# Two-block language-model forward pass with RWKV, gated linear and sparse attention

A Trainium2 kernel in Tile, and a series of changes to it. Each change is traced through the code, then its result is given.

The kernel runs two blocks over 256 tokens of width 2048: a pooling and RWKV-style block with a feed-forward part, then a block that joins gated linear attention with sparse attention. Most weights arrive in `raw` tiles through `nc.sync.dma_start`; `stream` splits each one that it handles into a rounded F32R part made by the Scalar engine and a remainder made by the Vector engine or GpSimd, and three matmuls per product accumulate in PSUM. PSUM is divided into four `acc`, two `fr` and two `ch` tiles, each `[128, 512]` F32 and therefore one bank. `rwkv_front` is a generator that prepares one 128-channel group in three stages, and `rwkv_chain` and `rwkv_post` consume its tiles. Semaphores and slot reuse are derived from the accesses to each tile, and `after` adds `NoSync` edges that only fix the order of chosen TensorE instructions.

## The inputs

The reference program's inputs, by name, type and shape:

~~~text
x: float32 [1, 256, 2048]
p: float32 [1, 1, 256, 256]
attn_norm: float32 [1, 2048]
w_in: float32 [1, 2048, 4384]
mu_shift: float32 [1, 3360]
w_vres_dn: float32 [0, 2048, 32]
mu_vres: float32 [0, 32]
v0: float32 [0, 1024]
v_up: float32 [0, 32, 1024]
pool_w: float32 [1, 4, 256, 256]
pool_scale: float32 [1, 1024]
w0: float32 [1, 1024]
w_up: float32 [1, 64, 1024]
a0: float32 [1, 1024]
a_up: float32 [1, 64, 1024]
g_up: float32 [1, 160, 1024]
k_k: float32 [1, 1024]
k_a: float32 [1, 1024]
r_k: float32 [1, 16, 64]
gn_g: float32 [1, 1024]
gn_b: float32 [1, 1024]
w_out: float32 [1, 2048, 2048]
mlp_norm: float32 [1, 2048]
w_ffn_up: float32 [1, 2048, 8192]
w_ffn_down: float32 [1, 8192, 2048]
ple_norm: float32 [1, 2048]
w_ple_gate: float32 [1, 2048, 2048]
w_ple_proj: float32 [1, 256, 2048]
final_norm: float32 [2048]
attn_norm_g_2: float32 [1, 2048]
w_in_2: float32 [1, 2048, 5672]
gla_conv_w_2: float32 [1, 4, 2048]
gla_gate_w2_2: float32 [1, 16, 512]
gla_gate_b_2: float32 [1, 512]
gla_norm_g_2: float32 [1, 256]
nsa_q_norm_g_2: float32 [1, 128]
nsa_kc_norm_g_2: float32 [1, 128]
nsa_ks_norm_g_2: float32 [1, 128]
nsa_kw_norm_g_2: float32 [1, 128]
cmp_k_pos_2: float32 [1, 32, 128]
cmp_k_w1_2: float32 [1, 4096, 128]
cmp_k_w2_2: float32 [1, 128, 128]
cmp_v_pos_2: float32 [1, 32, 128]
cmp_v_w1_2: float32 [1, 4096, 128]
cmp_v_w2_2: float32 [1, 128, 128]
w_out_2: float32 [1, 2048, 2048]
ffn_norm_g_2: float32 [1, 2048]
w_gate_2: float32 [1, 2048, 5632]
w_up_2: float32 [1, 2048, 5632]
w_down_2: float32 [1, 5632, 2048]
~~~

## The kernel

This version passes the check below. Parts that the changes do not touch are left out, as marked.

~~~python
import math
from contextlib import ExitStack
from functools import partial
import numpy as np
import concourse.bass as bass
import concourse.tile as tile
from concourse import mybir
F32 = mybir.dt.float32
F32R = mybir.dt.float32r
I32 = mybir.dt.int32
U8 = mybir.dt.uint8
AF = mybir.ActivationFunctionType
ALU = mybir.AluOpType
AX = mybir.AxisListType
PSUM = bass.MemoryType.PSUM
DRAM = bass.MemoryType.DRAM
T = 256
D = 2048
EPS = 1e-6
GN_EPS = 64e-5
KAPPA = math.exp(-0.5)
NEG = -1e30
def _constants():
# ... lines 24 to 29 left out
    reset = np.tile((np.arange(T) % 64 != 0).astype(f), (128, 1))
# ... lines 31 to 36 left out
    return {
        "ident": ident, "same": same, "center": ident - same / 64, "scores": scores, "rows32": rows, "reset": reset,
        "inv": np.tile(inv, (128, 1)), "causal": causal, "cmp_ok": cmp_ok,
        "halves": (0.5 * ((i[:, None] % 32 == np.arange(30)) & (i[:, None] < 64))).astype(f), "ones": np.ones((128, 1), f),
    }
CONST = _constants()
LEVELS = (1, 2, 4, 8, 16, 32, 64)
def _masks():
    i = np.arange(128)
    s, t = i[:, None], i[None, :]
    out = []
    for m in LEVELS:
        out.append((s // (2 * m) == t // (2 * m)) & (s // m % 2 == 0) & (t // m % 2 == 1))
    return np.concatenate([x.astype(np.float32) for x in out], axis=1)
GLA_MASKS = _masks()
COLS = {}
_PARAMS = [
# ... lines 54 to 62 left out
NCOL = _off
COFF = {}
# ... lines 65 to 68 left out
NCONST = _off
def lay_a(w, nt):
    k, n = w.shape
    full = np.zeros((k, nt * 128), np.float32) if nt * 128 != n else w
    if nt * 128 != n:
        full[:, :n] = w
    return np.ascontiguousarray(full.reshape(k // 1024, 8, 128, nt, 128).transpose(3, 0, 2, 1, 4))
def lay_b(w):
    k, n = w.shape
    return np.ascontiguousarray(w.reshape(k // 256, 2, 128, n // 512, 512).transpose(3, 0, 2, 1, 4))
def col(v):
    v = np.asarray(v).reshape(-1)
    return v.reshape(-1, 128).T
def arrays_of(inputs):
# ... lines 83 to 85 left out
    w = g["w_in"][0]
    zpad = np.zeros((D, 96), f)
    o = 1024
    parts = [w[:, o + 3072:o + 3200], w[:, o + 3200:o + 3328], np.concatenate([w[:, o + 3328:o + 3360], zpad], 1)]
    for j in range(8):
        for q in range(3):
            parts.append(w[:, o + q * 1024 + j * 128:o + q * 1024 + (j + 1) * 128])
    parts.append(w[:, :1024])
    a = {}
    a["xT"] = np.ascontiguousarray(x.T.reshape(4, 4, 128, T).transpose(0, 2, 1, 3))
    a["x"] = np.ascontiguousarray(x)
    a["w_in"] = lay_a(np.concatenate(parts, 1), 35)
    lora = np.zeros((8, 128, 384), f)
    lora[:, :64, :128] = g["w_up"][0].reshape(64, 8, 128).transpose(1, 0, 2)
    lora[:, 64:, :128] = g["a_up"][0].reshape(64, 8, 128).transpose(1, 0, 2)
    lora[:, :, 128:256] = g["g_up"][0][:128].reshape(128, 8, 128).transpose(1, 0, 2)
    lora[:, :32, 256:384] = g["g_up"][0][128:].reshape(32, 8, 128).transpose(1, 0, 2)
    a["lora"] = lora
    a["pool_w"] = np.ascontiguousarray(g["pool_w"][0].reshape(4, 2, 128, 256).transpose(0, 2, 1, 3))
    a["w_out"] = lay_b(g["w_out"][0])
    a["w_ffn_up"] = lay_b(g["w_ffn_up"][0])
    a["w_ffn_down"] = lay_b(g["w_ffn_down"][0])
    a["w_ple_gate"] = lay_b(g["w_ple_gate"][0])
    a["w_ple_proj"] = lay_b(g["w_ple_proj"][0])
    a["pT"] = np.ascontiguousarray(g["p"][0, 0].T.reshape(2, 128, T).transpose(1, 0, 2))
    a["final_norm"] = np.ascontiguousarray(g["final_norm"].reshape(1, D))
    v = g["w_in_2"][0]
    z16 = np.zeros((D, 16), f)
    z72 = np.zeros((D, 72), f)
    special = np.concatenate([v[:, 2048:2064], z16, v[:, 5648:5672], z72], 1)
    a["w_in_2a"] = lay_a(np.concatenate([special, v[:, 4112:4624], v[:, :2048]], 1), 21)
# ... lines 117 to 142 left out
def row(ap):
    return bass.AP(tensor=ap.tensor, offset=ap.offset, ap=[[0, 128], [1, ap.shape[-1]]])
class Kern:
    def __init__(self, tc, es, I):
        self.tc, self.nc, self.I, self.es = tc, tc.nc, I, es
        P = self.pool
# ... lines 149 to 154 left out
        self.acc = P("acc", 4, PSUM)
        self.fr = P("fr", 2, PSUM)
        self.ch = P("ch", 2, PSUM)
        self.late = None
        self.pre = []
        self.turn, self.share = 0, 0
    def pool(self, name, bufs, space=None, es=None):
        kw = {"space": space} if space is not None else {}
        return (es or self.es).enter_context(self.tc.tile_pool(name=name, bufs=bufs, **kw))
    def c(self, name):
        o, n = COFF[name]
        return self.cst[:, o:o + n]
    def p(self, name, j=0, n=1):
        o, _ = COLS[name]
        return self.cols[:, o + j:o + j + n]
    def rsqrt(self, pool, out, x, p0=0):
        nc = self.nc
        shape = [p0 + x.shape[0]] + list(x.shape[1:])
        t = pool.tile(shape, I32, name="rq_t", tag="rq_t" + str(shape), bufs=1)[p0:]
        b = pool.tile(shape, F32, name="rq_b", tag="rq_b" + str(shape), bufs=1)[p0:]
        y = out
        nc.vector.tensor_scalar(t, x.bitcast(I32), 1, None, op0=ALU.logical_shift_right)
        nc.vector.tensor_scalar(y.bitcast(I32), t, -1.0, float(0x5f3759df), op0=ALU.mult, op1=ALU.add)
        for _ in range(3):
            nc.vector.tensor_mul(b, y, y)
            nc.vector.scalar_tensor_tensor(b, b, -0.5, x, ALU.mult, ALU.mult)
            nc.vector.scalar_tensor_tensor(y, b, 1.5, y, ALU.add, ALU.mult)
    def head_rsqrt_sums(self, psum, pool, sq, same, guard):
        tag = "fr" if psum is self.fr else "ch"
        ps = psum.tile([128, 512], F32, name=tag, tag=tag)
        for t in range(2):
            self.mm(ps[:, 2 * t:2 * t + 2], sq[:, t * 128:(t + 1) * 128], same[:, ::64])
        r = pool.tile([128, 2, 2], F32, name="hr", tag="hr")
        m = pool.tile([128, 2, 2], F32, name="hm", tag="hm")
        guard(m, ps[:, :4].rearrange("p (t h) -> p t h", t=2))
        self.rsqrt(pool, r, m)
        return r
    def head_rsqrt_rows(self, psum, pool, r):
        nc = self.nc
        x = pool.tile([128, 2, 2, 64], F32, name="hx", tag="hx")
        nc.vector.tensor_copy(x, r.unsqueeze(3).to_broadcast([128, 2, 2, 64]))
        tag = "fr" if psum is self.fr else "ch"
        ps = psum.tile([128, 512], F32, name=tag, tag=tag)
        for t in range(2):
            nc.tensor.transpose(ps[:, t * 128:t * 128 + 128], x[:, t].rearrange("p h c -> p (h c)"), self.c("ident"))
        return ps[:, :T]
    def load(self, src, n=1024):
        r = self.raw.tile([128, 1024], F32, name="r", tag="r")[:, :n]
        self.nc.sync.dma_start(r, src)
        return r
    def stream(self, src):
        nc = self.nc
        r = self.pre.pop(0) if self.pre else self.load(src)
        h = self.hi.tile([128, 1024], F32R, name="h", tag="h")
        nc.scalar.copy(h, r)
        l = self.lo.tile([128, 1024], F32R, name="l", tag="l")
        self.turn += 1
        eng = nc.gpsimd if self.share and self.turn % self.share == 0 else nc.vector
        eng.tensor_sub(l, r, h.bitcast(F32))
        return h, l
    def split(self, hi, lo, src):
        self.nc.scalar.copy(hi, src)
        self.nc.vector.tensor_sub(lo, src, hi.bitcast(F32))
    def gemm_a(self, w, i, act, o=None):
        nc = self.nc
        if o is None:
            o = self.acc.tile([128, 512], F32, name="acc", tag="acc")[:, :T]
        n = len(act)
        k = 0
        for half in range(n // 8):
            h, l = self.stream(w[i, half].rearrange("p k n -> p (k n)"))
            for q in range(8):
                wh, wl = h[:, q * 128:(q + 1) * 128], l[:, q * 128:(q + 1) * 128]
                xh, xl = act[k]
                nc.tensor.matmul(o, wh, xh, start=k == 0, stop=False)
                nc.tensor.matmul(o, wh, xl, start=False, stop=False)
                nc.tensor.matmul(o, wl, xh, start=False, stop=k == n - 1)
                k += 1
        return o
    def act_pair(self):
        return [self.big.tile([128, 16, T], F32R, name="x" + p, tag="x" + p) for p in "hl"]
    def act_tiles(self):
        return [[x[:, k] for k in range(16)] for x in self.act_pair()]
    def quart_tile(self, part, dtype=F32):
        return self.quart.tile([128, 4, T], dtype, name="q" + part, tag="q" + part)
    def half_tiles(self, parts=2):
        out = [], []
        for _ in range(parts):
            for side, part in zip(out, "hl"):
                q = self.quart_tile(part, F32R)
                side += [q[:, k] for k in range(4)]
        return out
    def rstd_cols(self, pool, ss, n, eps):
        m = pool.tile(list(ss.shape), F32, name="ms", tag="ms", bufs=2)
        self.nc.vector.tensor_scalar(m, ss, 1.0 / n, eps, ALU.mult, ALU.add)
        r = pool.tile(list(ss.shape), F32, name="rs", tag="rs", bufs=2)
        self.rsqrt(pool, r, m)
        return r
    def rstd_rows(self, pool, r, ps=None):
        nc = self.nc
        ps = self.fr.tile([128, 512], F32, name="fr", tag="fr")
        for t in range(2):
            nc.tensor.transpose(ps[:, t * 128:(t + 1) * 128], r[:, t:t + 1].to_broadcast([128, 128]), self.c("ident"))
        rb = pool.tile([128, T], F32, name="rb", tag="rb")
        nc.vector.tensor_copy(rb, ps[:, :T])
        return rb
    def block1_in(self):
# ... lines 262 to 264 left out
        self.cols = self.const.tile([128, NCOL], F32, name="cols")
        self.cst = self.const.tile([128, NCONST], F32, name="cst")
        nc.scalar.dma_start(self.cols, I["cols"])
        raws = []
        zero = self.fp.tile([128, 512], F32, name="zero", tag="BKh")
        nc.vector.memset(zero, 0.0)
        warm = self.ch.tile([128, 512], F32, name="ch", tag="ch")
# ... lines 272 to 285 left out
    def block1_stats(self):
# ... lines 287 to 289 left out
        for q, r in enumerate(self.raws):
            sq = self.quart_tile("l")
            nc.scalar.activation(sq, r, AF.Square)
            part = self.fp.tile([128, T], F32, name="part", tag=("kk", "sq", "k2", "rkk")[q])
# ... lines 294 to 298 left out
        ps = self.fr.tile([128, 512], F32, name="fr", tag="fr")
# ... lines 300 to 303 left out
    def shifted(self, pool, ps, mu, tag, out=None, bufs=2):
        nc = self.nc
        z = pool.tile([128, T + 1], F32, name="z", tag="z_" + tag, bufs=bufs)
        F = self.fp
        nc.gpsimd.memset(z[:, 0:1], 0.0)
        nc.vector.tensor_mul(z[:, 1:], ps, self.rb)
        d = F.tile([128, T], F32, name="d", tag="zd")
        nc.gpsimd.tensor_sub(d, z[:, :T], z[:, 1:])
        if out is None:
            out = z[:, 1:]
        nc.vector.scalar_tensor_tensor(out, d, mu, z[:, 1:], ALU.mult, ALU.add)
        return out
    def mm(self, out, lhsT, rhs, start=True, stop=True):
        self.nc.tensor.matmul(out, lhsT, rhs, start=start, stop=stop)
    def first_tiles(self, w, n, act):
        nc = self.nc
        out = [self.acc.tile([128, 512], F32, name="acc", tag="acc")[:, :T] for _ in range(n)]
# ... lines 321 to 331 left out
    def rwkv_lora(self, act):
        nc, w = self.nc, self.I["w_in"]
        L = self.lp
# ... lines 335 to 339 left out
        for q in range(2):
            z = self.shifted(L, first[1 + q], self.p("mu_g", q), f"g{q}", bufs=1)
            nc.scalar.activation(z, z, AF.Tanh, scale=0.5)
            nc.vector.tensor_scalar(z, z, 0.5, 0.5, ALU.mult, ALU.add)
            sg.append(z)
        self.wa, self.sg = wa, sg
        h = self.const.tile([128, 24], F32, name="negs")
        nc.vector.tensor_scalar_mul(h[:, 0:8], self.p("w0", 0, 8), 0.5)
        nc.vector.tensor_scalar_mul(h[:, 8:16], self.p("a0", 0, 8), 0.5)
        nc.vector.tensor_scalar(h[:, 16:24], self.p("k_a", 0, 8), -1.0, 1.0, ALU.mult, ALU.add)
        self.h_w0, self.h_a0, self.omka = h[:, 0:8], h[:, 8:16], h[:, 16:24]
    def rwkv_front(self, j, act):
        nc, w = self.nc, self.I["w_in"]
        F, S = self.fp, self.store
        lora = F.tile([128, 128], F32, name="lora", tag="lora", bufs=2)
        nc.scalar.dma_start(lora, self.I["lora"][j, :, :128])
        def tmp(tag, shape=(128, T), bufs=1, pool=F):
            return pool.tile(list(shape), F32, name=tag, tag=tag, bufs=bufs)
        if j in (3, 4):
            x = self.quart_tile("h").rearrange("p k t -> p (k t)")
            AR = x[:, :512].rearrange("p (c x t) -> p c x t", c=4, x=2)
            BKt = x[:, 512:].rearrange("p (c t) -> p c t", c=4)
            G = self.quart_tile("l").rearrange("p k t -> p (k t)").rearrange("p (h c t) -> p h c t", h=2, c=4)
        else:
            AR = S.tile([128, 4, 2, 64], F32, name="AR", tag="AR", bufs=4)
            G = S.tile([128, 2, 4, 128], F32, name="G", tag="G", bufs=4)
            BKt = S.tile([128, 4, 128], F32, name="BKt", tag="BKt", bufs=4)
        if j == 3:
            x = self.quart_tile("l").rearrange("p k t -> p (k t)")
            UV, bv = x[:, :512].rearrange("p (c t) -> p c t", c=4), x[:, 512:768]
        else:
            UV = S.tile([128, 4, 128], F32, name="UV", tag="UV", bufs=5)
            bv = tmp("bv", bufs=5, pool=S)
        pc = S.tile([128, 4], F32, name="pc", tag="pc", bufs=6)
        rk = self.acc.tile([128, 512], F32, name="acc", tag="acc")
# ... lines 375 to 381 left out
        v = vp[:, 64:]
        sq = tmp("sq")
        nc.scalar.activation(sq, zk, AF.Square, scale=self.p("k_k", j))
        hr = self.head_rsqrt_sums(self.fr, F, sq, self.c("same"), lambda o, i: nc.vector.tensor_scalar_max(o, i, 1e-24))
        sig = []
        for q, bias in ((0, self.h_w0), (1, self.h_a0)):
            ps = self.fr.tile([128, 512], F32, name="fr", tag="fr")
            self.mm(ps[:, :T], lora[q * 64:(q + 1) * 64, :128], self.wa[q * 64:(q + 1) * 64])
            x = tmp(f"sig{q}")
            nc.scalar.activation(x, ps[:, :T], AF.Tanh, bias=bias[:, j:j + 1], scale=0.5)
            nc.scalar.activation(x, x, AF.Copy, bias=0.5, scale=0.5)
            sig.append(x)
        yield
        sg, a = sig
        cum = tmp("cum")
        nc.vector.tensor_tensor_scan(cum, self.c("reset"), sg, 0.0, ALU.mult, ALU.add)
        e_in = tmp("e_in")
        nc.scalar.activation(e_in, cum, AF.Exp, scale=-KAPPA)
# ... lines 400 to 415 left out
        k2 = tmp("k2")
        nc.scalar.activation(k2, a, AF.Identity, scale=self.p("k_a", j), bias=self.omka[:, j:j + 1])
        nc.vector.tensor_mul(k2, k2, zk)
        b = a
        nc.vector.tensor_mul(b, kk, a)
        nc.vector.tensor_mul(AR[:, :, 1], v4(zr), v4(e_in))
        BKh = tmp("BKh", (128, 512)).rearrange("p (c x s) -> p c x s", c=4, x=2)
        nc.gpsimd.tensor_mul(BKh[:, :, 0], v4(b), v4(e_inv))
        nc.gpsimd.tensor_mul(BKh[:, :, 1], v4(k2), v4(e_inv))
        BKe = tmp("BKe", (128, 512)).rearrange("p (c x s) -> p c x s", c=4, x=2)
        nc.gpsimd.tensor_mul(BKe[:, :, 0], v4(b), v4(e_end))
        nc.gpsimd.tensor_mul(BKe[:, :, 1], v4(k2), v4(e_end))
        rkk = tmp("rkk")
        nc.vector.scalar_tensor_tensor(rkk, k2, self.p("r_k", j), zr, ALU.mult, ALU.mult)
        ps = self.fr.tile([128, 512], F32, name="fr", tag="fr")
        self.mm(ps[:, :T], self.c("same"), rkk)
        nc.vector.tensor_mul(bv, ps[:, :T], v)
        yield
        m = self.c("scores").unsqueeze(1).to_broadcast([128, 4, 128])
        for h in range(2):
            ps = self.fr.tile([128, 512], F32, name="fr", tag="fr")
            for c in range(4):
                sl = slice(h * 64, h * 64 + 64)
                self.mm(ps[:, c * 128:(c + 1) * 128], BKh[sl, c].rearrange("p x s -> p (x s)"),
                        AR[sl, c].rearrange("p x s -> p (x s)"))
            nc.scalar.copy(G[:, h], ps.rearrange("p (c t) -> p c t", c=4))
            nc.gpsimd.tensor_mul(G[:, h], G[:, h], m)
        ps = self.fr.tile([128, 512], F32, name="fr", tag="fr")
        for c in range(4):
            nc.tensor.transpose(ps[:, c * 128:(c + 1) * 128], BKe[:, c].rearrange("p x s -> p (x s)"), self.c("ident"))
        nc.scalar.copy(BKt, ps.rearrange("p (c t) -> p c t", c=4))
        ps = self.fr.tile([128, 512], F32, name="fr", tag="fr")
        for c in range(4):
            self.mm(ps[:, c * 128:(c + 1) * 128], vp[:, c * 64:c * 64 + 128], self.c("center"))
        nc.scalar.copy(UV[64:], ps[64:].rearrange("p (c t) -> p c t", c=4))
        yield dict(AR=AR, G=G, BKt=BKt, UV=UV, bv=bv, pc=pc, j=j)
    def rwkv_inverse(self, tiles):
        nc = self.nc
        R = self.ip
        nb = len(tiles) * 16
        nd = self.dram.tile([nb, 32, 32], F32, name="nd", tag="nd")
# ... lines 457 to 463 left out
        N = R.tile([4 * nb, 32, 32], F32, name="N", tag="N")
        for g in range(4):
            q_.dma_start(N[g * nb:(g + 1) * nb], nd)
        X = R.tile([4 * nb, 8, 32], F32, name="X", tag="X")
        eng = nc.vector
        eng.tensor_copy(X, self.c("rows32").rearrange("b (i t) -> b i t", i=8))
        for s in range(31):
            w, r = 31 - s, s // 4 + 1
            t = R.tile([4 * nb, 128], F32, name="xt", tag="xt", bufs=2)
# ... lines 473 to 476 left out
        xd = self.dram.tile([nb, 8, 4, 32], F32, name="xd", tag="xd")
# ... lines 478 to 480 left out
        for i, d in enumerate(tiles):
            G = d["G"]
# ... lines 483 to 487 left out
            x11 = R.tile([32, 2, 4, 32], F32, name="x11", tag="x11")
            nc.vector.transpose(x11.rearrange("s h c t -> s (h c) t"), G[0:32, :, :, 0:32].rearrange("s h c t -> s (h c) t"))
            pe = self.ch.tile([128, 512], F32, name="ch", tag="ch")
            E = R.tile([64, 2, 4, 32], F32, name="E", tag="E")
# ... lines 492 to 504 left out
    def after(self, ins, first):
        self.tc.add_manual_dep(ins.ins, first.ins.name, mybir.DependencyInfo(
            mybir.DependencyClass.NoSync, mybir.DependencyReason.DATA), reason="bank")
    def rwkv_chain(self, tiles):
        nc = self.nc
        C = self.cp
        for d in tiles:
            d["S"] = C.tile([128, 128], F32, name="S", tag="S", bufs=2)
            nc.gpsimd.memset(d["S"], 0.0)
            d["Y"] = C.tile([128, 4, 2, 64], F32, name="Y", tag="Y", bufs=2)
        heads = [slice(0, 64), slice(64, 128)]
        for c in range(4):
            for d in tiles:
                AR, G, UV, BKt, S = d["AR"], d["G"], d["UV"], d["BKt"], d["S"]
                ps = self.ch.tile([128, 512], F32, name="ch", tag="ch")
                rhs = C.tile([64, 128], F32, name="rhs", tag="rhs", bufs=2)
# ... lines 521 to 531 left out
                if c < 3:
                    m = nc.tensor.matmul(ps[:, 384:512], BKt[:, c], UV[:, c], start=True, stop=True)
                    self.after(m, last)
                    for h, hs in enumerate(heads):
                        nc.vector.scalar_tensor_tensor(S[hs, hs], S[hs, hs], d["pc"][hs, c:c + 1],
                                                       ps[hs, 384 + h * 64:448 + h * 64], ALU.mult, ALU.add)
                nc.scalar.copy(d["Y"][64:, c], ps[64:, :128].rearrange("p (h i) -> p h i", h=2))
    def rwkv_post(self, tiles, mix, bank=None):
        nc = self.nc
        C = self.cp
        ss = C.tile([128, 16], F32, name="pss", tag="pss")
        loras = []
        for i, d in enumerate(tiles):
            lora = C.tile([128, 256], F32, name="lorag", tag="lorag", bufs=2)
            nc.scalar.dma_start(lora, self.I["lora"][d["j"], :, 128:])
            loras.append(lora)
            Y8 = d["Y"][64:].rearrange("p c h i -> p (c h) i")
            sq = C.tile([128, 8, 64], F32, name="psq", tag="psq")
            nc.scalar.activation(sq[64:], Y8, AF.Square)
            nc.vector.reduce_sum(ss[64:, 8 * i:8 * i + 8], sq[64:], AX.X)
        nc.vector.tensor_scalar(ss[64:], ss[64:], 1.0 / 64, GN_EPS, ALU.mult, ALU.add)
        r = C.tile([128, 16], F32, name="psr", tag="psr")
        self.rsqrt(C, r[64:], ss[64:], 64)
        for i, d in enumerate(tiles):
            j, Y, lora = d["j"], d["Y"], loras[i]
            Y8 = Y[64:].rearrange("p c h i -> p (c h) i")
            nc.vector.tensor_mul(Y8, Y8, r[64:, 8 * i:8 * i + 8].unsqueeze(2).to_broadcast([64, 8, 64]))
            ps = bank if bank is not None else self.fr.tile([128, 512], F32, name="fr", tag="fr")
            self.mm(ps[:, T:], lora[:, :128], self.sg[0], True, False)
            self.mm(ps[:, T:], lora[:, 128:], self.sg[1], False, True)
            for c in range(4):
                nc.tensor.transpose(ps[:, c * 64:c * 64 + 64], Y[64:, c].rearrange("p h i -> p (h i)"),
                                    self.c("ident")[64:, 64:])
            y = C.tile([128, T], F32, name="y", tag="y")
# ... lines 566 to 569 left out
    def pool_path(self, act, mix, side):
        nc = self.nc
        U = self.fp
        pending = None
        for g in range(4):
            if g % 2 == 0:
                w = self.raw.tile([128, 1024], F32, name="r", tag="r").rearrange("p (g n) -> p g n", g=2)
                nc.sync.dma_start(w, self.I["pool_w"][g:g + 2].rearrange("g p k n -> p g (k n)"))
            ds = []
            ps2 = self.acc.tile([128, 512], F32, name="acc", tag="acc")
            for q in range(2):
                self.gemm_a(self.I["w_in"], 27 + 2 * g + q, act, ps2[:, q * T:q * T + T])
            for q in range(2):
                ps = ps2[:, q * T:q * T + T]
                u = U.tile([128, 64 + T], F32, name="u", tag="vp", bufs=2)[:, :16 + T]
# ... lines 585 to 587 left out
                for step in range(g + 1):
                    b = U.tile([128, 512], F32, name="us", tag="BKh" if step % 2 else "BKe")[:, :16 + T]
# ... lines 590 to 592 left out
                d = U.tile([128, T], F32, name="pd", tag=("sig0", "sig1", "cum", "e_in")[g % 2 * 2 + q])
                nc.vector.scalar_tensor_tensor(d, a[:, 16:], 1.0 / m, u[:, 16:], ALU.mult, ALU.subtract)
                f = U.tile([128, 16], F32, name="pf", tag="pf")
# ... lines 596 to 604 left out
    def pool_out(self, g, w, ds, mix):
        nc = self.nc
        bank = self.acc.tile([128, 512], F32, name="acc", tag="acc")
        for o in range(2):
            ps = bank[:, o * T:o * T + T]
            for k in range(2):
                c0 = k * 256 + o * 128
                self.mm(ps, w[:, g % 2, c0:c0 + 128], ds[k], k == 0, k == 1)
            j = 2 * g + o
            y = self.fp.tile([128, T], F32, name="py", tag="kk")
            nc.vector.tensor_scalar_mul(y, ps[:, :T], self.p("pool_scale", j))
            self.split(mix[0][j], mix[1][j], y)
    def block1_mix(self):
# ... lines 618 to 630 left out
        bank = self.acc.tile([128, 512], F32, name="acc", tag="acc")
# ... lines 632 to 653 left out
    def ple_proj(self):
# ... lines 655 to 657 left out
        for k, tags in enumerate((("e_end", "k2"), ("rkk", "sq"))):
            h, l = (F.tile([128, T], F32R, name="p" + t, tag=t) for t in tags)
            self.split(h, l, p0[:, k * T:k * T + T])
            act.append((h, l))
        self.proj_dram = self.dram.tile([2, 128, D], F32, name="pj", tag="pj")
        for n in range(4):
            ps = self.acc2()
            self.gemm_b_part(ps, self.I["w_ple_proj"], n, act, 0, True, True)
            stage = self.raw.tile([128, 1024], F32, name="r", tag="r")
            for t in range(2):
                y = stage[:, t * 512:t * 512 + 512]
                nc.scalar.activation(y, ps[t], AF.Copy, scale=0.5)
                nc.scalar.dma_start(self.proj_dram[t, :, n * 512:n * 512 + 512], y)
    def gemm_b_part(self, ps, w, n, act, k0, first, last, side=None):
        nc = self.nc
        nk = len(act)
        late = self.late
        self.late = None
        for c in range(nk // 2):
            if c == 3 and late:
                late(self.last_mm)
            h, l = self.stream(w[n, k0 // 2 + c].rearrange("p k n -> p (k n)"))
            for q in range(2):
                k = 2 * c + q
                wh, wl = h[:, q * 512:(q + 1) * 512], l[:, q * 512:(q + 1) * 512]
                xh, xl = act[k]
                for t in range(2):
                    ah, al = xh[:, t * 128:(t + 1) * 128], xl[:, t * 128:(t + 1) * 128]
                    nc.tensor.matmul(ps[t], ah, wh, start=first and k == 0, stop=False)
                    nc.tensor.matmul(ps[t], ah, wl, start=False, stop=False)
                    self.last_mm = nc.tensor.matmul(ps[t], al, wh, start=False, stop=last and k == nk - 1)
            if side is not None:
                next(side, None)
    def acc2(self):
        return [self.acc.tile([128, 512], F32, name="acc", tag="acc") for _ in range(2)]
# ... lines 693 to 707 left out
    def begin_norm(self, gain, halves=False):
        self.n_gain = self.p(gain, 0, 16) if isinstance(gain, str) else gain
        parts = [self.half_tiles(), self.half_tiles()] if halves else [self.act_tiles()]
        self.n_act = [x for part in parts for x in zip(*part)]
        self.n_ss = self.small.tile([128, 2, 4], F32, name="nss", tag="nss", bufs=2)
    def norm_chunk(self, n):
        self.square_chunk(self.n_ss, n)
        if n < 3:
            self.late = partial(self.norm_turn, n)
        else:
            self.norm_turn(n)
    def norm_turn(self, n, anchor=None):
        nc = self.nc
        banks = [self.fr.tile([128, 512], F32, name="fr", tag="fr") for _ in range(2)]
# ... lines 722 to 739 left out
    def square_chunk(self, ss, n):
        sl = slice(n * 512, n * 512 + 512)
        for t in range(2):
            j = self.junk.tile([128, 512], F32, name="junk", tag="junk")
            self.nc.scalar.activation(j, self.x[:, t, sl], AF.Square, accum_out=ss[:, t, n:n + 1])
    def end_norm(self, ss=None):
        s = self.small.tile([128, 2], F32, name="nsum", tag="nsum", bufs=2)
        self.nc.vector.reduce_sum(s, self.n_ss if ss is None else ss, AX.X)
        return s
    def load_x(self):
        self.x = self.res.tile([128, 2, D], F32, name="x_res")
        for t in range(2):
            self.nc.scalar.dma_start(self.x[:, t], self.I["x"][t * 128:(t + 1) * 128])
    def add_x(self, n, ps, scale=None):
        nc = self.nc
        for t in range(2):
            xs = self.x[:, t, n * 512:n * 512 + 512]
            if scale is None:
                nc.vector.tensor_add(xs, xs, ps[t])
            else:
                nc.vector.scalar_tensor_tensor(xs, ps[t], scale[:, t:t + 1], xs, ALU.mult, ALU.add)
    def block1(self):
# ... lines 762 to 774 left out
        r2 = self.small.tile([128, 2], F32, name="r2", tag="r2")
# ... lines 776 to 779 left out
        hidden = {}
        def down(s, add):
            for n in range(4):
                ps = self.acc2()
                self.gemm_b_part(ps, I["w_ffn_down"], n, hidden[s], s * 8, True, True)
                add(n, ps)
        def last(n, ps):
            self.add_x(n, ps, r2)
            self.norm_chunk(n)
        for s in range(8):
            hidden[s] = list(zip(*self.half_tiles()))
            for i in range(2):
                ps = self.acc2()
                self.gemm_b_part(ps, I["w_ffn_up"], 2 * s + i, act, 0, True, True)
                c = []
                for t in range(2):
                    a = tp.tile([128, 512], F32, name="relu", tag="relu")
                    nc.scalar.activation(a, ps[t], AF.Relu)
                    c.append(tp.tile([128, 512], F32, name="relu2", tag=f"relu2{t}"))
                    nc.vector.tensor_mul(c[t], a, a)
                self.late = partial(self.to_hidden, c, hidden[s][4 * i:4 * i + 4])
                if s and i == (s == 7):
                    down(s - 1, lambda n, ps: self.add_x(n, ps, r2))
        self.begin_norm("ple_norm")
        down(7, last)
        es.close()
        self.ple()
    def to_hidden(self, cols, chunks, anchor):
        nc = self.nc
        banks = [self.fr.tile([128, 512], F32, name="fr", tag="fr") for _ in range(2)]
        for k in range(4):
            for t in range(2):
                o = k % 2 * 256 + t * 128
                m = nc.tensor.transpose(banks[k // 2][:, o:o + 128], cols[t][:, k * 128:k * 128 + 128], self.c("ident"))
                self.after(m, anchor)
        for k in range(4):
            self.split(*chunks[k], banks[k // 2][:, k % 2 * 256:k % 2 * 256 + 256])
    def finish_out1(self, n, ps):
        self.add_x(n, ps)
        self.norm_chunk(n)
    def ple(self):
# ... lines 821 to 824 left out
        rh = self.small.tile([128, 2], F32, name="rh", tag="r2")
        nc.vector.tensor_scalar_mul(rh, r, 0.5)
        act = self.n_act
        gg = self.small.tile([128, 16], F32, name="gg", tag="gg")
        nc.vector.tensor_mul(gg, self.p("final_norm", 0, 16), self.p("attn_norm_g_2", 0, 16))
        fn = tp.tile([128, D], F32, name="fn")
        nc.scalar.dma_start(fn, row(I["final_norm"]))
        proj = tp.tile([128, 2, D], F32, name="proj")
# ... lines 833 to 835 left out
        ss4 = self.small.tile([128, 2, 4], F32, name="ss4", tag="ss4b")
        def gains(n, anchor=None):
            sl = slice(n * 512, n * 512 + 512)
            self.norm_turn(n, anchor)
            for t in range(2):
                g = tp.tile([128, 512], F32, name="gate", tag="gate", bufs=2)
                nc.vector.tensor_mul(self.x[:, t, sl], self.x[:, t, sl], fn[:, sl])
                nc.scalar.activation(g, self.x[:, t, sl], AF.Square, accum_out=ss4[:, t, n:n + 1])
        for n in range(4):
# ... lines 845 to 847 left out
            for t in range(2):
                g = tp.tile([128, 512], F32, name="gate", tag="gate", bufs=2)
# ... lines 850 to 856 left out
        m34 = self.small.tile([128, 4], F32, name="m34", tag="m34")
# ... lines 858 to 861 left out
        r = self.small.tile([128, 4], F32, name="r34", tag="r34")
# ... lines 863 to 867 left out
        self.x_dram = self.dram.tile([2, 128, D], F32, name="xd2", tag="xd2")
# ... lines 869 to 872 left out
    def block2(self, out):
        nc, I = self.nc, self.I
        act = self.n_act
        W = I["w_in_2a"]
# ... lines 877 to 882 left out
        def scaled(ps, pool, tag, bufs=1):
            z = pool.tile([128, T], F32, name=tag, tag=tag, bufs=bufs)
            nc.vector.tensor_mul(z, ps, self.rb2)
            return z
        Q = self.sh.tile([128, 4, T], F32, name="Q")
        Kt = self.sh.tile([128, 4, T], F32, name="Kt")
        Vg = self.sh.tile([128, 2, 8, 128], F32, name="Vg")
        hconv = self.sh.tile([128, 64], F32, name="hconv")
# ... lines 891 to 894 left out
        Xs = self.np.tile([128, 2048], F32, name="X", tag="P1")
        Xs = [Xs[:, i * 960:i * 960 + 960].rearrange("p (j h n) -> p j h n", j=32, h=2) for i in range(2)]
        for i, n in enumerate("kv"):
            z = self.np.tile([128, 2, T], F32, name="cz", tag="Ssb", bufs=2)
# ... lines 899 to 903 left out
        KT, V = self.nsa_kv(act, self.compress_hidden([self.compress_split(x) for x in Xs], hidden))
        kcT, vc = [self.compress(n, x) for n, x in zip("kv", hidden)]
        for h in range(2):
            QT = self.nsa_q(act, h)
# ... lines 908 to 918 left out
        rh = self.small.tile([128, 2], F32, name="rh34", tag="rh34")
        nc.vector.tensor_scalar_mul(rh, self.r34, 0.5)
        for n in range(2):
            ps = self.acc2()
            self.gemm_b_part(ps, I["w_in_2b"], 4 + n, act, 0, True, True)
            so = self.gp.tile([128, 4, T], F32, name="so", tag=("b", "so")[n]).rearrange("p (t a) c -> p t (a c)", t=2)
# ... lines 925 to 934 left out
        self.x = self.res.tile([128, 2, D], F32, name="x_res2")
# ... lines 936 to 943 left out
    def finish_out2(self, n, ps):
        self.add_x(n, ps)
        self.norm_chunk(n)
    def nsa_gates(self, sp):
        nc = self.nc
        g = self.sh.tile([64, T], F32, name="gsig")
        nc.scalar.activation(g[32:64], sp[32:64], AF.Tanh, scale=0.5)
        nc.vector.tensor_scalar(g[32:64], g[32:64], 0.5, 0.5, ALU.mult, ALU.add)
        ps = self.fr.tile([128, 512], F32, name="fr", tag="fr")
        for t in range(2):
            nc.tensor.transpose(ps[:, t * 32:t * 32 + 32], g[32:64, t * 128:t * 128 + 128], self.c("ident")[32:64, 32:64])
        gates = self.sh.tile([128, 2, 32], F32, name="gates")
        nc.vector.tensor_copy(gates, ps[:, :64].rearrange("p (t g) -> p t g", t=2))
        return gates
    def compress_in(self, n, z, X):
        nc = self.nc
        pos = self.p(n + "_pos", 0, 32)
        for h in range(2):
            zv = z[:, h].rearrange("p (b i) -> p i b", i=16)
            for q in range(2):
                nc.vector.tensor_add(X[:, q * 16:q * 16 + 16, h], zv[:, :, q:q + 15],
                                     pos[:, q * 16:q * 16 + 16].unsqueeze(2).to_broadcast([128, 16, 15]))
    def compress_split(self, X):
        nc = self.nc
        out = []
        for q in range(2):
            XX = self.gp.tile([128, 4, T], F32R, name="XX", tag="b" if out else "E", bufs=1 if out else 2)
            XX = XX.rearrange("p k t -> p (k t)").rearrange("p (j a n) -> p j a n", a=2, n=32)
# ... lines 972 to 977 left out
    def compress_hidden(self, Xs, hidden):
        nc = self.nc
        for n, X in zip("kv", Xs):
            ps = self.ch.tile([128, 512], F32, name="ch", tag="ch")
            hidden.append(ps)
            for c in range(4):
                r = self.load(self.I[f"cmp_{n}_w1"][c].rearrange("p j n -> p (j n)"))
                for q, (pool, tag) in enumerate(((self.hi, "h"), (self.lo, "l"))):
                    w = pool.tile([128, 1024], F32R, name=tag, tag=tag)
# ... lines 987 to 995 left out
    def compress(self, n, ps):
        nc, N = self.nc, self.np
        parts = self.raw.tile([128, 1024], F32, name="r", tag="r")[:64, :256].rearrange("p (a n) -> p a n", a=2)
        nc.scalar.copy(parts, ps[:64, :256].rearrange("p (a n) -> p a n", a=2))
        ps = self.ch.tile([128, 512], F32, name="ch", tag="ch")
        for a in range(2):
            self.mm(ps[:, :30], parts[:, a], self.c("halves")[:64], a == 0, a == 1)
        th = N.tile([128, 30], F32, name="cth", tag="cth2")
        nc.scalar.activation(th, ps[:, :30], AF.Tanh)
        hid = N.tile([128, 30], F32, name="chid", tag="chid")
        nc.vector.scalar_tensor_tensor(hid, th, 1.0, ps[:, :30], ALU.add, ALU.mult)
        w2 = N.tile([128, 128], F32, name="w2", tag="w2")
        nc.scalar.dma_start(w2, self.I[f"cmp_{n}_w2"])
        ps = self.ch.tile([128, 512], F32, name="ch", tag="ch")
        o = N.tile([15, 2, 128], F32, name="c" + n)
# ... lines 1011 to 1015 left out
        ss = N.tile([15, 2], F32, name="css")
        j = N.tile([15, 128], F32, name="cj")
# ... lines 1018 to 1020 left out
        sr = N.tile([15, 2], F32, name="csr")
        self.rsqrt(N, sr, ss)
        nc.vector.tensor_mul(o, o, sr.unsqueeze(2).to_broadcast([15, 2, 128]))
        ps = self.ch.tile([128, 512], F32, name="ch", tag="ch")
        kT = N.tile([128, 2, 15], F32, name="kcT")
# ... lines 1026 to 1029 left out
    def normed_heads(self, ps, t):
        nc, N = self.nc, self.np
        kx = N.tile([128, 4, 128], F32, name="kx", tag="kx", bufs=1)
        nc.scalar.activation(kx, ps.rearrange("p (h d) -> p h d", h=4), AF.Copy, scale=self.r34[:, t:t + 1])
        sq = N.tile([128, 512], F32, name="kxs", tag="Ssb", bufs=2).rearrange("p (h d) -> p h d", h=4)
        nc.scalar.activation(sq, kx, AF.Square)
        ss = N.tile([128, 4], F32, name="kss", tag="kss", bufs=2)
        nc.vector.reduce_sum(ss, sq, AX.X)
        nc.vector.tensor_scalar(ss, ss, 1.0 / 128, EPS, ALU.mult, ALU.add)
        sr = N.tile([128, 4], F32, name="ksr", tag="ksr", bufs=2)
        self.rsqrt(N, sr, ss)
        nc.vector.tensor_mul(kx, kx, sr.unsqueeze(2).to_broadcast([128, 4, 128]))
        p = self.fr.tile([128, 512], F32, name="fr", tag="fr")
# ... lines 1043 to 1045 left out
    def nsa_kv(self, act, side):
        nc, N = self.nc, self.np
        KT = N.tile([128, 2, 2, T], F32, name="KT")
        V = N.tile([128, 2, 4, 128], F32, name="V")
# ... lines 1050 to 1060 left out
    def nsa_q(self, act, kv):
        nc = self.nc
        QT = self.np.tile([128, 4, T], F32, name="QT", tag="QT", bufs=2)
        ps = self.acc2()
        self.gemm_b_part(ps, self.I["w_in_2b"], 2 + kv, act, 0, True, True)
        for t in range(2):
            p = self.normed_heads(ps[t], t)
            nc.scalar.activation(QT[:, :, t * 128:t * 128 + 128], p, AF.Copy, scale=self.p("q_g"))
        return QT
    def nsa_attend(self, kv, QT, KT, V, kcT, vc, gates, mix):
# ... lines 1071 to 1073 left out
        ps = self.ch.tile([128, 512], F32, name="ch", tag="ch")
# ... lines 1075 to 1078 left out
        sc = N.tile([128, 2, 4, 15], F32, name="csc", tag="csc")
        ok = self.c("cmp_ok").rearrange("p (t n) -> p t n", t=2).unsqueeze(2).to_broadcast([128, 2, 4, 15])
        cmp_neg = N.tile([128, 30], F32, name="cneg", tag="cneg")
# ... lines 1082 to 1086 left out
        mx = N.tile([128, 8], F32, name="cmx", tag="cmx")
# ... lines 1088 to 1100 left out
        PC = []
        for t in range(2):
            PC.append(N.tile([15, 4, 128], F32, name="PC", tag="PC", bufs=2))
            ps = self.ch.tile([128, 512], F32, name="ch", tag="ch")
# ... lines 1105 to 1108 left out
        def scores(t, h):
            w = t * 128 + 128
            ps = self.ch.tile([128, 512], F32, name="ch", tag="ch")
            so = ps[:, :2 * w].rearrange("p (a s) -> p a s", a=2)
            self.mm(so, QT[:, h, t * 128:t * 128 + 128], KT[:, kv, :, :w])
            S = N.tile([128, 2, T], F32, name="S", tag="Ssb", bufs=2)[:, :, :w]
            nc.vector.tensor_add(S, so, causal[:, 256 - w:].unsqueeze(1).to_broadcast([128, 2, w]))
            m = N.tile([128, 2], F32, name="m", tag="mx", bufs=2)
            nc.vector.reduce_max(m, S, AX.X)
            nc.vector.tensor_scalar_mul(m, m, -scale)
            sm = N.tile([128, 2], F32, name="sm", tag="sm", bufs=2)
# ... lines 1120 to 1128 left out
        S = scores(*todo[0])
        for i, (t, h) in enumerate(todo):
            nextS = scores(*todo[i + 1]) if i < 7 else None
            if h == 0:
                P = N.tile([128, 2048], F32, name="P", tag="P1")[:, :(t + 1) * 1024].rearrange(
                    "p (a s h t) -> p a s h t", a=2, h=4, t=128)
            if t == 1 or h % 2 == 0:
                pst = self.ch.tile([128, 512], F32, name="ch", tag="ch")
# ... lines 1137 to 1145 left out
            S = nextS
            if h < 3:
                continue
            ps = self.ch.tile([128, 512], F32, name="ch", tag="ch")
# ... lines 1150 to 1159 left out
    def conv(self, i, ps, w, Q, Kt):
        nc, H = self.nc, self.sh
        u = H.tile([128, T + 3], F32, name="cu", tag="cu", bufs=2)
        nc.gpsimd.memset(u[:, :3], 0.0)
        nc.vector.tensor_mul(u[:, 3:], ps, self.rb2)
        c = H.tile([128, T], F32, name="cc", tag="cc", bufs=3)
        nc.gpsimd.tensor_scalar_mul(c, u[:, :T], w[:, i:i + 1])
        for q in range(1, 4):
            m = H.tile([128, T], F32, name="cm", tag="cm", bufs=2)
            nc.scalar.mul(m, u[:, q:q + T], w[:, q * 16 + i:q * 16 + i + 1])
            nc.gpsimd.tensor_add(c, c, m)
        th = H.tile([128, T], F32, name="cth", tag="cth", bufs=2)
# ... lines 1172 to 1175 left out
    def v_rows(self, i, c, Vg):
        nc = self.nc
        p = self.acc.tile([128, 512], F32, name="acc", tag="acc")
        for t in range(2):
            nc.tensor.transpose(p[:, t * 128:t * 128 + 128], c[:, t * 128:t * 128 + 128], self.c("ident"))
        nc.scalar.copy(Vg[:, :, i - 8], p[:, :256].rearrange("p (t e) -> p t e", t=2))
    def gla_scores(self, sp, Q, K):
        nc, G = self.nc, self.gp
        gw = self.raw.tile([128, 1024], F32, name="r", tag="r")[:16, :512]
        nc.sync.dma_start(gw, self.I["gate_w2"])
        mraw = self.raw.tile([128, 1024], F32, name="r", tag="r")[:, :896]
        nc.sync.dma_start(mraw, self.I["gla_masks"])
        masks = G.tile([128, 7, 128], U8, name="masks")
        nc.scalar.copy(masks, mraw.rearrange("p (m t) -> p m t", m=7))
        b = G.tile([128, 4, T], F32, name="b", tag="b")
        e = G.tile([128, 4, T], F32, name="e", tag="E", bufs=2)
        mn = G.tile([128, 4, T], F32, name="mn", tag="E", bufs=2)
        for h in range(4):
            if h % 2 == 0:
                ps = self.fr.tile([128, 512], F32, name="fr", tag="fr")
# ... lines 1196 to 1205 left out
        scA = G.tile([128, 4, T], F32, name="scA")
        scB = G.tile([128, 4, 128], F32, name="scB")
        sc = [scA[:, :, :128], scB]
        ps = [self.fr.tile([128, 512], F32, name="fr", tag="fr") for _ in range(2)]
# ... lines 1210 to 1216 left out
        def flat(x):
            return x.rearrange("p h t -> p (h t)")
        for li, m in enumerate(LEVELS):
            E = G.tile([128, 4, T], F32, name="E", tag="E", bufs=2)
# ... lines 1221 to 1232 left out
            for t in range(2):
                ps = self.fr.tile([128, 512], F32, name="fr", tag="fr")
# ... lines 1235 to 1239 left out
        E = G.tile([128, 4, T], F32, name="E", tag="E", bufs=2)
        end = G.tile([128, 4], F32, name="end")
# ... lines 1242 to 1249 left out
        ps = self.fr.tile([128, 512], F32, name="fr", tag="fr")
# ... lines 1251 to 1254 left out
    def gla_out(self, sc, Vg):
        nc, G = self.nc, self.gp
        scA, scB = sc
        rs = G.tile([128, 2, 4], F32, name="grs")
        o = [G.tile([128, 4, 256], F32, name="go", tag="E", bufs=2) for _ in range(2)]
        for t in range(2):
            for hp in range(2):
                ps = self.fr.tile([128, 512], F32, name="fr", tag="fr")
                last = None
                for q in range(2):
# ... lines 1265 to 1274 left out
                    j = self.sh.tile([128, 256], F32, name="gj", tag="cth", bufs=2)
# ... lines 1276 to 1278 left out
        gr = G.tile([128, 2, 4], F32, name="grr")
        self.rsqrt(G, gr.rearrange("p t h -> p (t h)"), rs8)
        return o, gr
    def gla_gate(self, h, o, gr, so, mix):
        nc, G = self.nc, self.gp
        if h == 0:
            self.hng = G.tile([128, 2], F32, name="hng")
# ... lines 1286 to 1288 left out
        ps = self.fr.tile([128, 512], F32, name="fr", tag="fr")
        for a in range(2):
            for t in range(2):
                nc.tensor.transpose(ps[:, a * 256 + t * 128:a * 256 + t * 128 + 128],
                                    o[t][:, h, a * 128:a * 128 + 128], self.c("ident"))
        for a in range(2):
# ... lines 1295 to 1299 left out
    def ffn2(self, r, out):
# ... lines 1301 to 1305 left out
        def store(n, ps):
            self.add_x(n, ps)
            for t in range(2):
                sl = slice(n * 512, n * 512 + 512)
                nc.sync.dma_start(out[t * 128:t * 128 + 128, sl], self.x[:, t, sl])
        def down(s, add):
            for n in range(4):
                ps = self.acc2()
                self.gemm_b_part(ps, I["w_down_2"], n, hidden(s), s * 8, True, True)
                add(n, ps)
        def hidden(s):
            return list(zip(*(x[s % 2 * 8:s % 2 * 8 + (8 if s < 5 else 4)] for x in tiles)))
        for g in range(11):
            ps = self.acc2()
            self.gemm_b_part(ps, I["w_gate_2"], g, act, 0, True, True)
            gate = []
            for t in range(2):
                gate.append(tp.tile([128, 512], F32, name="gate", tag=f"gate{t}"))
# ... lines 1324 to 1334 left out
def body(tc, I, out):
    es = ExitStack()
    k = Kern(tc, es, I)
    k.block1()
    k.block2(out)
    es.close()
def kernel(**inputs):
    import concourse.bacc as bacc
    from concourse.bass_utils import run_bass_kernel_spmd
    arrays = arrays_of(inputs)
    nc = bacc.Bacc("TRN2", target_bir_lowering=False, num_devices=1)
    I = {n: nc.dram_tensor(n, a.shape, mybir.dt.from_np(a.dtype), kind="ExternalInput").ap() for n, a in arrays.items()}
    out = nc.dram_tensor("out", (T, D), F32, kind="ExternalOutput").ap()
    with tile.TileContext(nc, schedule_with_timeline_sim=True) as tc:
        body(tc, I, out)
    r = run_bass_kernel_spmd(nc, [arrays], core_ids=[0])
    return r.results[0]["out"].reshape(1, T, D)
~~~

## The check

Each version is built for the chip and then run in the instruction-level simulator with its race detector on. The run must end, and the outputs must be finite and agree with the reference within bounds. A version can fail by a data race (a PSUM bank conflict among them), a semaphore race, a deadlock, NaN or inf, wrong values, a read of memory that it has not written, or a refusal by the build. The simulator fills memory that was never written with NaN and refuses most reads of bytes that still belong to an earlier tile. Tile gives a tile its slot at its first write; tiles of one tag take their slots in the order in which the code first writes them, while other ready work may be reordered; a deadlock over slots is found when the kernel is built.

## Change 1, to the kernel above

~~~diff
--- before.py
+++ after.py
@@ -384,11 +384,17 @@
         nc.scalar.activation(sq, zk, AF.Square, scale=self.p("k_k", j))
         hr = self.head_rsqrt_sums(self.fr, F, sq, self.c("same"), lambda o, i: nc.vector.tensor_scalar_max(o, i, 1e-24))
         sig = []
+        ps = self.fr.tile([128, 512], F32, name="fr", tag="fr")
+        last = None
+        for q in range(2):
+            m = nc.tensor.matmul(ps[:, q * T:q * T + T], lora[q * 64:(q + 1) * 64, :128],
+                                 self.wa[q * 64:(q + 1) * 64], start=True, stop=True)
+            if last is not None:
+                self.after(m, last)
+            last = m
         for q, bias in ((0, self.h_w0), (1, self.h_a0)):
-            ps = self.fr.tile([128, 512], F32, name="fr", tag="fr")
-            self.mm(ps[:, :T], lora[q * 64:(q + 1) * 64, :128], self.wa[q * 64:(q + 1) * 64])
             x = tmp(f"sig{q}")
-            nc.scalar.activation(x, ps[:, :T], AF.Tanh, bias=bias[:, j:j + 1], scale=0.5)
+            nc.scalar.activation(x, ps[:, q * T:q * T + T], AF.Tanh, bias=bias[:, j:j + 1], scale=0.5)
             nc.scalar.activation(x, x, AF.Copy, bias=0.5, scale=0.5)
             sig.append(x)
         yield
@@ -432,13 +438,18 @@
         nc.vector.tensor_mul(bv, ps[:, :T], v)
         yield
         m = self.c("scores").unsqueeze(1).to_broadcast([128, 4, 128])
+        banks = [self.fr.tile([128, 512], F32, name="fr", tag="fr") for _ in range(2)]
+        last = None
+        for c in range(4):
+            for h in range(2):
+                sl = slice(h * 64, h * 64 + 64)
+                one = nc.tensor.matmul(banks[h][:, c * 128:(c + 1) * 128], BKh[sl, c].rearrange("p x s -> p (x s)"),
+                                       AR[sl, c].rearrange("p x s -> p (x s)"), start=True, stop=True)
+                if last is not None:
+                    self.after(one, last)
+                last = one
         for h in range(2):
-            ps = self.fr.tile([128, 512], F32, name="fr", tag="fr")
-            for c in range(4):
-                sl = slice(h * 64, h * 64 + 64)
-                self.mm(ps[:, c * 128:(c + 1) * 128], BKh[sl, c].rearrange("p x s -> p (x s)"),
-                        AR[sl, c].rearrange("p x s -> p (x s)"))
-            nc.scalar.copy(G[:, h], ps.rearrange("p (c t) -> p c t", c=4))
+            nc.scalar.copy(G[:, h], banks[h].rearrange("p (c t) -> p c t", c=4))
             nc.gpsimd.tensor_mul(G[:, h], G[:, h], m)
         ps = self.fr.tile([128, 512], F32, name="fr", tag="fr")
         for c in range(4):
~~~

The change puts both `lora` products of `rwkv_front` into one `fr` tile and alternates the two heads' score matmuls between two `fr` tiles, ordered by `after`. Two things are to be checked: whether the matmuls on rows 0–63 and 64–127 of `lora` never write their shared bank at once, and whether both tiles in `banks` can get slots in the order `after` imposes.

The pool `fr` is `P("fr", 2, PSUM)`, and one `[128, 512]` F32 tile fills 2048 bytes per partition, a whole bank. The new pair writes columns 0–255 and 256–511 of one such `ps`, both on 128 output partitions. For q = 0 the stationary operand is rows 0–63 of `lora`, for q = 1 rows 64–127, so the two products sit in different row tiles of the array.

`self.after(m, last)` records a `NoSync` edge: it places the second matmul behind the first and makes nothing wait for the first to complete. The Trainium skill's "TensorE: Matmul & The Clock Gate" says matmuls in distinct row groups run concurrently, about 4 ns apart. Its "PSUM — Partial Sum Buffer" says different row tiles must not write one bank and quadrant together, and that software has to order them.

In the score loop, head 0 writes only `banks[0]` and head 1 only `banks[1]`, first written in that order, so two slots suffice. The `lora` pair, two stages earlier, already writes its shared bank unordered.

Verdict: it fails with a data race.

Result: the version failed with a data race.

~~~text
PsumBankConflict: PSUM bank conflict (core 0): PE WRITE(fr_645) and the earlier PE WRITE(fr_645) both use PSUM bank 5, partitions 0-31, and nothing orders them: the earlier instruction is PE instruction #318 and engine PE is only synchronized with PE instructions through #298. PSUM collision: two Tensor Engine matmuls from different row tiles (stationary operands at SBUF partitions 0 and 64, tiling mode 64x128) write the same PSUM bank quadrant (partitions 0-127 and 0-127) without ordering. The PE array runs different row tiles of one tiling mode concurrently; on trn2 this is NRT error 1004 (PSUM_COLLISION) at 4 or more fp32 columns per matmul and silently wrong sums at 1-2 columns. Order the two with a semaphore wait, or put them on different banks. (neuron-cc's scheduler fences such pairs, in a pass concourse does not run; Tile serializes the accesses to each PSUM bank.)
[cut]
~~~

## Change 2, to the kernel above

This one passes the check and is taken as given; a later change starts from it.

~~~diff
--- before.py
+++ after.py
@@ -95,11 +95,11 @@
     a["xT"] = np.ascontiguousarray(x.T.reshape(4, 4, 128, T).transpose(0, 2, 1, 3))
     a["x"] = np.ascontiguousarray(x)
     a["w_in"] = lay_a(np.concatenate(parts, 1), 35)
-    lora = np.zeros((8, 128, 384), f)
+    lora = np.zeros((8, 128, 512), f)
     lora[:, :64, :128] = g["w_up"][0].reshape(64, 8, 128).transpose(1, 0, 2)
-    lora[:, 64:, :128] = g["a_up"][0].reshape(64, 8, 128).transpose(1, 0, 2)
-    lora[:, :, 128:256] = g["g_up"][0][:128].reshape(128, 8, 128).transpose(1, 0, 2)
-    lora[:, :32, 256:384] = g["g_up"][0][128:].reshape(32, 8, 128).transpose(1, 0, 2)
+    lora[:, 64:, 128:256] = g["a_up"][0].reshape(64, 8, 128).transpose(1, 0, 2)
+    lora[:, :, 256:384] = g["g_up"][0][:128].reshape(128, 8, 128).transpose(1, 0, 2)
+    lora[:, :32, 384:512] = g["g_up"][0][128:].reshape(32, 8, 128).transpose(1, 0, 2)
     a["lora"] = lora
     a["pool_w"] = np.ascontiguousarray(g["pool_w"][0].reshape(4, 2, 128, 256).transpose(0, 2, 1, 3))
     a["w_out"] = lay_b(g["w_out"][0])
@@ -155,7 +155,7 @@
         self.acc = P("acc", 4, PSUM)
         self.fr = P("fr", 2, PSUM)
         self.ch = P("ch", 2, PSUM)
-        self.late = None
+        self.late, self.last_mm = None, None
         self.pre = []
         self.turn, self.share = 0, 0
     def pool(self, name, bufs, space=None, es=None):
@@ -228,7 +228,7 @@
                 xh, xl = act[k]
                 nc.tensor.matmul(o, wh, xh, start=k == 0, stop=False)
                 nc.tensor.matmul(o, wh, xl, start=False, stop=False)
-                nc.tensor.matmul(o, wl, xh, start=False, stop=k == n - 1)
+                self.last_mm = nc.tensor.matmul(o, wl, xh, start=False, stop=k == n - 1)
                 k += 1
         return o
     def act_pair(self):
@@ -351,8 +351,8 @@
     def rwkv_front(self, j, act):
         nc, w = self.nc, self.I["w_in"]
         F, S = self.fp, self.store
-        lora = F.tile([128, 128], F32, name="lora", tag="lora", bufs=2)
-        nc.scalar.dma_start(lora, self.I["lora"][j, :, :128])
+        lora = F.tile([128, 256], F32, name="lora", tag="lora")
+        nc.scalar.dma_start(lora, self.I["lora"][j, :, :256])
         def tmp(tag, shape=(128, T), bufs=1, pool=F):
             return pool.tile(list(shape), F32, name=tag, tag=tag, bufs=bufs)
         if j in (3, 4):
@@ -382,13 +382,32 @@
         v = vp[:, 64:]
         sq = tmp("sq")
         nc.scalar.activation(sq, zk, AF.Square, scale=self.p("k_k", j))
-        hr = self.head_rsqrt_sums(self.fr, F, sq, self.c("same"), lambda o, i: nc.vector.tensor_scalar_max(o, i, 1e-24))
+        ps = self.fr.tile([128, 512], F32, name="fr", tag="fr")
+        run = []
+        for t in range(2):
+            run.append(nc.tensor.matmul(ps[:, T + 2 * t:T + 2 * t + 2], sq[:, t * 128:(t + 1) * 128],
+                                        self.c("same")[:, ::64], start=True, stop=True))
+        if j:
+            run.append(nc.tensor.matmul(ps[:, :T], self.c("same"), self.sums[0], start=True, stop=True))
+        for a, b in zip(run, run[1:]):
+            self.after(b, a)
+        hr = F.tile([128, 2, 2], F32, name="hr", tag="hr")
+        hm = F.tile([128, 2, 2], F32, name="hm", tag="hm")
+        nc.vector.tensor_scalar_max(hm, ps[:, T:T + 4].rearrange("p (t h) -> p t h", t=2), 1e-24)
+        self.rsqrt(F, hr, hm)
+        if j:
+            nc.vector.tensor_mul(self.sums[1], ps[:, :T], self.sums[2])
+        first_sum = run[-1]
         sig = []
+        ps = self.fr.tile([128, 512], F32, name="fr", tag="fr")
+        last = first_sum
+        for q in range(2):
+            m = nc.tensor.matmul(ps[:, q * T:q * T + T], lora[:, q * 128:q * 128 + 128], self.wa, start=True, stop=True)
+            self.after(m, last)
+            last = m
         for q, bias in ((0, self.h_w0), (1, self.h_a0)):
-            ps = self.fr.tile([128, 512], F32, name="fr", tag="fr")
-            self.mm(ps[:, :T], lora[q * 64:(q + 1) * 64, :128], self.wa[q * 64:(q + 1) * 64])
             x = tmp(f"sig{q}")
-            nc.scalar.activation(x, ps[:, :T], AF.Tanh, bias=bias[:, j:j + 1], scale=0.5)
+            nc.scalar.activation(x, ps[:, q * T:q * T + T], AF.Tanh, bias=bias[:, j:j + 1], scale=0.5)
             nc.scalar.activation(x, x, AF.Copy, bias=0.5, scale=0.5)
             sig.append(x)
         yield
@@ -427,18 +446,25 @@
         nc.gpsimd.tensor_mul(BKe[:, :, 1], v4(k2), v4(e_end))
         rkk = tmp("rkk")
         nc.vector.scalar_tensor_tensor(rkk, k2, self.p("r_k", j), zr, ALU.mult, ALU.mult)
-        ps = self.fr.tile([128, 512], F32, name="fr", tag="fr")
-        self.mm(ps[:, :T], self.c("same"), rkk)
-        nc.vector.tensor_mul(bv, ps[:, :T], v)
+        self.sums = rkk, bv, v
         yield
+        if j == 7:
+            ps = self.fr.tile([128, 512], F32, name="fr", tag="fr")
+            self.mm(ps[:, :T], self.c("same"), rkk)
+            nc.vector.tensor_mul(bv, ps[:, :T], v)
         m = self.c("scores").unsqueeze(1).to_broadcast([128, 4, 128])
+        banks = [self.fr.tile([128, 512], F32, name="fr", tag="fr") for _ in range(2)][::-1]
+        last = None
+        for c in range(4):
+            for h in range(2):
+                sl = slice(h * 64, h * 64 + 64)
+                one = nc.tensor.matmul(banks[h][:, c * 128:(c + 1) * 128], BKh[sl, c].rearrange("p x s -> p (x s)"),
+                                       AR[sl, c].rearrange("p x s -> p (x s)"), start=True, stop=True)
+                if last is not None:
+                    self.after(one, last)
+                last = one
         for h in range(2):
-            ps = self.fr.tile([128, 512], F32, name="fr", tag="fr")
-            for c in range(4):
-                sl = slice(h * 64, h * 64 + 64)
-                self.mm(ps[:, c * 128:(c + 1) * 128], BKh[sl, c].rearrange("p x s -> p (x s)"),
-                        AR[sl, c].rearrange("p x s -> p (x s)"))
-            nc.scalar.copy(G[:, h], ps.rearrange("p (c t) -> p c t", c=4))
+            nc.scalar.copy(G[:, h], banks[h].rearrange("p (c t) -> p c t", c=4))
             nc.gpsimd.tensor_mul(G[:, h], G[:, h], m)
         ps = self.fr.tile([128, 512], F32, name="fr", tag="fr")
         for c in range(4):
@@ -543,7 +569,7 @@
         loras = []
         for i, d in enumerate(tiles):
             lora = C.tile([128, 256], F32, name="lorag", tag="lorag", bufs=2)
-            nc.scalar.dma_start(lora, self.I["lora"][d["j"], :, 128:])
+            nc.scalar.dma_start(lora, self.I["lora"][d["j"], :, 256:])
             loras.append(lora)
             Y8 = d["Y"][64:].rearrange("p c h i -> p (c h) i")
             sq = C.tile([128, 8, 64], F32, name="psq", tag="psq")
~~~

## Change 3, on top of change 2

~~~diff
--- before.py
+++ after.py
@@ -155,7 +155,7 @@
         self.acc = P("acc", 4, PSUM)
         self.fr = P("fr", 2, PSUM)
         self.ch = P("ch", 2, PSUM)
-        self.late, self.last_mm = None, None
+        self.late = None
         self.pre = []
         self.turn, self.share = 0, 0
     def pool(self, name, bufs, space=None, es=None):
@@ -228,7 +228,7 @@
                 xh, xl = act[k]
                 nc.tensor.matmul(o, wh, xh, start=k == 0, stop=False)
                 nc.tensor.matmul(o, wh, xl, start=False, stop=False)
-                self.last_mm = nc.tensor.matmul(o, wl, xh, start=False, stop=k == n - 1)
+                nc.tensor.matmul(o, wl, xh, start=False, stop=k == n - 1)
                 k += 1
         return o
     def act_pair(self):
@@ -382,28 +382,14 @@
         v = vp[:, 64:]
         sq = tmp("sq")
         nc.scalar.activation(sq, zk, AF.Square, scale=self.p("k_k", j))
-        ps = self.fr.tile([128, 512], F32, name="fr", tag="fr")
-        run = []
-        for t in range(2):
-            run.append(nc.tensor.matmul(ps[:, T + 2 * t:T + 2 * t + 2], sq[:, t * 128:(t + 1) * 128],
-                                        self.c("same")[:, ::64], start=True, stop=True))
-        if j:
-            run.append(nc.tensor.matmul(ps[:, :T], self.c("same"), self.sums[0], start=True, stop=True))
-        for a, b in zip(run, run[1:]):
-            self.after(b, a)
-        hr = F.tile([128, 2, 2], F32, name="hr", tag="hr")
-        hm = F.tile([128, 2, 2], F32, name="hm", tag="hm")
-        nc.vector.tensor_scalar_max(hm, ps[:, T:T + 4].rearrange("p (t h) -> p t h", t=2), 1e-24)
-        self.rsqrt(F, hr, hm)
-        if j:
-            nc.vector.tensor_mul(self.sums[1], ps[:, :T], self.sums[2])
-        first_sum = run[-1]
+        hr = self.head_rsqrt_sums(self.fr, F, sq, self.c("same"), lambda o, i: nc.vector.tensor_scalar_max(o, i, 1e-24))
         sig = []
         ps = self.fr.tile([128, 512], F32, name="fr", tag="fr")
-        last = first_sum
+        last = None
         for q in range(2):
             m = nc.tensor.matmul(ps[:, q * T:q * T + T], lora[:, q * 128:q * 128 + 128], self.wa, start=True, stop=True)
-            self.after(m, last)
+            if last is not None:
+                self.after(m, last)
             last = m
         for q, bias in ((0, self.h_w0), (1, self.h_a0)):
             x = tmp(f"sig{q}")
@@ -446,14 +432,12 @@
         nc.gpsimd.tensor_mul(BKe[:, :, 1], v4(k2), v4(e_end))
         rkk = tmp("rkk")
         nc.vector.scalar_tensor_tensor(rkk, k2, self.p("r_k", j), zr, ALU.mult, ALU.mult)
-        self.sums = rkk, bv, v
+        ps = self.fr.tile([128, 512], F32, name="fr", tag="fr")
+        self.mm(ps[:, :T], self.c("same"), rkk)
+        nc.vector.tensor_mul(bv, ps[:, :T], v)
         yield
-        if j == 7:
-            ps = self.fr.tile([128, 512], F32, name="fr", tag="fr")
-            self.mm(ps[:, :T], self.c("same"), rkk)
-            nc.vector.tensor_mul(bv, ps[:, :T], v)
         m = self.c("scores").unsqueeze(1).to_broadcast([128, 4, 128])
-        banks = [self.fr.tile([128, 512], F32, name="fr", tag="fr") for _ in range(2)][::-1]
+        banks = [self.fr.tile([128, 512], F32, name="fr", tag="fr") for _ in range(2)]
         last = None
         for c in range(4):
             for h in range(2):
~~~

The change returns the `bv` sum to its own `rwkv_front`, calls `head_rsqrt_sums` again in place of the combined sums, drops the added `last_mm` assignments, and keeps the padded `lora` and interleaved score matmuls. Two things are to be checked: whether the two heads' row halves never write one `fr` bank at once under the `after` order, and whether `self.last_mm` is set before any `late` call reads it.

`BKh[sl, c]` and `AR[sl, c]` cover rows 0–63 for h = 0 and rows 64–127 for h = 1, so the eight score matmuls alternate between two row tiles. Head h writes only `banks[h]`, one 2048-byte bank. The `after` chain begins with `banks[0]`, then `banks[1]`, the order of their first writes, so they take the two `fr` slots in turn. The `fr` tiles that the printed lines of `rwkv_front` write before them are read by `nc.vector.tensor_scalar_max`, the `AF.Tanh` activations and `nc.vector.tensor_mul(bv, ps[:, :T], v)`, none of which needs anything from `banks`, so none of these tiles holds a slot back. Among these eight matmuls, different row tiles always write different banks. The `lora` pair does share a bank, but `lora[:, q * 128:q * 128 + 128]` and `self.wa` have all 128 rows, so it has a single row tile.

`late(self.last_mm)` stands in `gemm_b_part` under `if c == 3 and late:`. Chunks c = 0, 1 and 2 of the same call come first, and each assigns `self.last_mm` four times, over two q and two t. Twelve assignments precede the read, so the ones dropped from `__init__` and `gemm_a` supply nothing that it needs.

Verdict: it passes the check.

Result: the version passed the check.

## Change 4, on top of change 3

~~~diff
--- before.py
+++ after.py
@@ -437,18 +437,13 @@
         nc.vector.tensor_mul(bv, ps[:, :T], v)
         yield
         m = self.c("scores").unsqueeze(1).to_broadcast([128, 4, 128])
-        banks = [self.fr.tile([128, 512], F32, name="fr", tag="fr") for _ in range(2)]
-        last = None
-        for c in range(4):
-            for h in range(2):
+        for h in range(2):
+            ps = self.fr.tile([128, 512], F32, name="fr", tag="fr")
+            for c in range(4):
                 sl = slice(h * 64, h * 64 + 64)
-                one = nc.tensor.matmul(banks[h][:, c * 128:(c + 1) * 128], BKh[sl, c].rearrange("p x s -> p (x s)"),
-                                       AR[sl, c].rearrange("p x s -> p (x s)"), start=True, stop=True)
-                if last is not None:
-                    self.after(one, last)
-                last = one
-        for h in range(2):
-            nc.scalar.copy(G[:, h], banks[h].rearrange("p (c t) -> p c t", c=4))
+                self.mm(ps[:, c * 128:(c + 1) * 128], BKh[sl, c].rearrange("p x s -> p (x s)"),
+                        AR[sl, c].rearrange("p x s -> p (x s)"))
+            nc.scalar.copy(G[:, h], ps.rearrange("p (c t) -> p c t", c=4))
             nc.gpsimd.tensor_mul(G[:, h], G[:, h], m)
         ps = self.fr.tile([128, 512], F32, name="fr", tag="fr")
         for c in range(4):
~~~

The change replaces the score matmuls alternating over `banks` with a loop that fills, copies and masks one `fr` tile per head, keeping the padded `lora` products. Two things are to be checked: whether score matmuls of different row halves never write the same `fr` bank at once, and whether the zero rows of `lora` keep each half of `self.wa` out of the other's product.

In the new loop `ps = self.fr.tile([128, 512], F32, name="fr", tag="fr")` is drawn once per head, and its four matmuls use one `sl`: rows 0–63 for h = 0, rows 64–127 for h = 1. Within a tile there is thus one row tile, writing columns 0–511 in four pieces. The second head's tile either has the other `fr` slot, which is another bank, or the first head's slot after its release. That release depends on `nc.scalar.copy(G[:, h], ...)`, which reads the four finished products. In both cases the two row halves never write one bank together.

`lora` starts as `np.zeros((8, 128, 512), f)`; `w_up` fills rows 0–63 of columns 0–127, and `a_up` fills rows 64–127 of columns 128–255. The DMA of `[j, :, :256]` brings the zeros along, so none of the 256 columns is unwritten. With q = 0, rows 64–127 of `self.wa` meet zeros; with q = 1, rows 0–63 do. Each 128-row sum therefore equals its own 64-row product, and columns 0–255 and 256–511 of `ps` stay separate.

Verdict: it passes the check.

Result: the version passed the check.
